# A hybrid block of gated linear attention, short convolution and feed-forward network

A Trainium2 kernel in Tile, and a series of changes to it. Each change is traced through the code, then its result is given.

The kernel runs 2048 rows as two halves of two 512-row blocks: norm and input projection, gated linear attention with a short convolution, output projection, then a gated feed-forward network and a final norm. Large products split each fp32 operand into a high and a low part and issue three matmuls; most are done by `unit`, a seven-product block scheme (Strassen-Winograd) over weight sums S1 to S4 and operand differences T1 to T4. Operands rotate through 28 `op` slots, weights through four `wq` slots, work tiles through the `t` and `b` tags, and PSUM through eight banks. Python generators in `background` and `ahead` interleave attention chunks, splits and norms with the products through `tick`. The framework orders engines and DMAs from the recorded accesses of each tile, DRAM scratch tiles included.

## The inputs

The reference program's inputs, by name, type and shape:

~~~text
x: float32 [1, 2048, 1024]
norm1_g: float32 [1, 1024]
w_in: float32 [1, 1024, 3088]
w_gate_up: float32 [1, 16, 256]
b_gate: float32 [1, 256]
gla_norm_g: float32 [1, 128]
conv_w: float32 [1, 3, 512]
w_out: float32 [1, 1024, 1024]
norm2_g: float32 [1, 1024]
w_ffn_gate: float32 [1, 1024, 2816]
w_ffn_up: float32 [1, 1024, 2816]
w_ffn_down: float32 [1, 2816, 1024]
norm_f_g: float32 [1024]
~~~

## The kernel

This version passes the check below.

~~~python
from contextlib import ExitStack
from collections import deque
from itertools import chain
import concourse.bass as bass
import concourse.tile as tile
from concourse import mybir
from concourse._compat import with_exitstack
from concourse.masks import make_identity
F32 = mybir.dt.float32
F32R = mybir.dt.float32r
U32 = mybir.dt.uint32
AF = mybir.ActivationFunctionType
ALU = mybir.AluOpType
PSUM = bass.MemoryType.PSUM
DRAM = bass.MemoryType.DRAM
P = 128
D = 1024
SEQ = 2048
PB = 512
NB = SEQ // PB
KD = D // P
PT = PB // P
HEADS = 4
DFF = 2816
NF = DFF // P
GROUPS = (0, 2, 5, 8)
LAST_GROUP = GROUPS[-1]
EPS = 1e-6
PRODUCTS = [
    ("A11", "B11"), ("S1", "T1"), ("S2", "T2"), ("A12", "B21"),
    ("S3", "T3"), ("S4", "B22"), ("A22", "T4"),
]
LATER = ("B21", "T3", "B22", "T4")
C_G1, C_G2, C_GF, C_BG, C_GN, C_CW = 0, 8, 16, 24, 26, 27
N_SMALL = 39
@with_exitstack
def tile_hymba_block(ctx, tc, x, xt, win, wa, wgu, wout, wffn, wdown, wdown_first, small, out):
    nc = tc.nc
    act, dve, pool, pe = nc.scalar, nc.vector, nc.gpsimd, nc.tensor
    def pool_of(name, bufs, **kw):
        return ctx.enter_context(tc.tile_pool(name=name, bufs=bufs, **kw))
    const = pool_of("const", 1)
    opp = pool_of("opp", 28)
    rawp = pool_of("rawp", 2)
    wqp = pool_of("wqp", 4)
    tp = pool_of("tp", 9)
    tiny = pool_of("tiny", 2)
    ps = pool_of("ps", 8, space=PSUM)
    dram = pool_of("dram", 1, space=DRAM)
    mixing = ExitStack()
    mixer = mixing.enter_context(tc.tile_pool(name="mixer", bufs=1))
    mtiny = mixing.enter_context(tc.tile_pool(name="mtiny", bufs=2))
    bx = [mixing.enter_context(tc.tile_pool(name="bx", bufs=11)), None]
    ident = mixer.tile([P, P], F32, name="ident")
    make_identity(nc, ident)
    ones = const.tile([P, P], F32, name="ones")
    dve.memset(ones[:], 1.0)
    mask = mixer.tile([P, 2, P], F32, name="mask")
    dve.memset(mask[:], 1.0)
    pool.affine_select(
        out=mask[:], in_=mask[:], compare_op=ALU.is_ge, fill=0.0, base=0,
        pattern=[[0, 2], [1, P]], channel_multiplier=-1,
    )
    one_t = ones[:, 0:1]
    sml = const.tile([P, N_SMALL], F32, name="sml")
    nc.sync.dma_start(sml[:], small)
    wgu_sb = mixer.tile([P, 256], F32, name="wgu_sb")
    wa_sb = mixer.tile([P, (KD + 1) * 64], F32R, name="wa_sb")
    dve.memset(wa_sb[:, KD * 64 :].bitcast(F32), 0.0)
    scores = mixer.tile([P, HEADS, P], F32, name="scores")
    dve.memset(scores[:], 0.0)
    carry = mixer.tile([P, HEADS, P], F32, name="carry")
    dve.memset(carry[:], 0.0)
    state = [mixer.tile([P, P], F32, name=f"state{i}") for i in range(2)]
    halo = mixer.tile([P, 4, 2], F32, name="halo")
    dve.memset(halo[:], 0.0)
    def scratch(name, n):
        return [
            [dram.tile([P, PB], F32, name=f"{name}{b}_{i}") for i in range(n)] for b in range(NB)
        ]
    s_kq, s_d, s_v, s_g = scratch("sk", 4), scratch("sd", 2), scratch("sv", 4), scratch("sg", 4)
    s_x1 = scratch("sx", KD)
    s_mix = [[dram.tile([P, 2, PB], F32, name=f"sm{b}_{k}") for k in range(4)] for b in range(NB)]
    s_gla = [dram.tile([P, HEADS, 2, PB], F32, name=f"sgla{b}") for b in range(NB)]
    s_act = [
        [
            {
                n: dram.tile([P, 2, PB], F32, name=f"sa{half}_{m}_{n}")
                for n in ("B11", "B12", "B21", "B22", "T1", "T2", "T3", "T4")
            }
            for m in range(NF // 2)
        ]
        for half in range(2)
    ]
    s_h2 = {n: [dram.tile([P, PB], F32, name=f"sf{n}_{k}") for k in range(4)] for n in LATER}
    s_h2p = {
        n: [dram.tile([P, 2, PB], F32, name=f"sh{n}_{k}") for k in range(4)] for _, n in PRODUCTS
    }
    s_h1 = {
        n: [dram.tile([P, 2, PB], F32, name=f"si{n}_{k}") for k in range(4)] for _, n in PRODUCTS
    }
    s_rb = [dram.tile([P, PB], F32, name=f"srb{b}") for b in range(NB)]
    def col(c):
        return sml[:, c : c + 1]
    def bank(name="mm"):
        return ps.tile([P, PB], F32, name=name, tag="mm")
    def tt(name):
        return tp.tile([P, PB], F32, name=name, tag="t")
    def bt(name, shape=(P, PB)):
        return bx[0].tile(list(shape), F32, name=name, tag="b")
    def load(dst, src):
        return nc.sync.dma_start(dst, src)
    def store(dst, src):
        return nc.sync.dma_start(dst, src)
    last_hi, raw_loads = [], []
    def split(src, hi, lo):
        last_hi[:] = [act.activation(hi, src, AF.Copy)]
        return dve.tensor_tensor(lo, src, hi.bitcast(F32), ALU.subtract)
    def rsqrt(y, v, l, y0):
        act.activation(l, v, AF.Ln)
        act.activation(y0, l, AF.Exp, scale=-0.5)
        dve.tensor_tensor(l, y0, y0, ALU.mult)
        dve.scalar_tensor_tensor(l, l, -0.5, v, ALU.mult, ALU.mult)
        dve.scalar_tensor_tensor(y, l, 1.5, y0, ALU.add, ALU.mult)
    def column_rstd(ssq, n, rb=None):
        rb = ssq if rb is None else rb
        tot = bank("tot")
        pe.matmul(tot[:], ones[:], ssq[:], start=True, stop=True)
        finish_rstd(rb, tot, n)
        return rb
    def finish_rstd(v, tot, n):
        l, y0 = bt("l"), bt("y0")
        dve.tensor_scalar(v[:], tot[:], 1.0 / n, EPS, ALU.mult, ALU.add)
        rsqrt(v[:], v[:], l[:], y0[:])
    background = []
    pace, ahead, hurry = [0], [], []
    def step():
        while background:
            try:
                next(background[0])
                return
            except StopIteration:
                background.pop(0)
    def tick():
        pace[0] += 1
        if pace[0] % 2 == 0 or hurry:
            step()
        elif ahead and pace[0] % 4 == 1:
            next(ahead[0], None)
    def unhurried():
        hurry.clear()
        yield
    def drain_background(until=lambda: False):
        while background and not until():
            step()
    def split_op(src):
        o = opp.tile([P, 2, PB], F32R, name="op", tag="op")
        split(src, o[:, 0, :], o[:, 1, :])
        return o
    def no_operands():
        return {b: [] for _, b in PRODUCTS}
    def combine(src, g, rb, put):
        order = [kj for k in range(4) for kj in ((k, 0), (k, 1), (k + 4, 1), (k + 4, 0))]
        ahead = deque()
        def fetch():
            if order:
                k, j = order.pop(0)
                h = bt("h")
                load(h[:], src(k, j))
                ahead.append((k, j, h))
        def quad():
            k, j, h = ahead.popleft()
            fetch()
            return scaled(col(g + k), rb[j], h)
        fetch()
        fetch()
        for k in range(4):
            b11 = quad()
            put("B11", k, b11)
            yield
            b12, t1 = quad(), bt("t1")
            pool.tensor_tensor(t1[:], b12[:], b11[:], ALU.subtract)
            put("T1", k, t1)
            yield
            b22 = quad()
            pool.tensor_tensor(t1[:], b22[:], t1[:], ALU.subtract)
            put("T2", k, t1)
            yield
            pool.tensor_tensor(b12[:], b22[:], b12[:], ALU.subtract)
            put("T3", k, b12)
            yield
            b21 = quad()
            put("B21", k, b21)
            yield
            pool.tensor_tensor(t1[:], b21[:], t1[:], ALU.subtract)
            put("T4", k, t1)
            yield
            put("B22", k, b22)
            yield
    def build_first(quad, w, later):
        ops = {b: [] for _, b in PRODUCTS}
        h, o = {}, {}
        quarters = ("A11", "A12"), ("A21", "A22")
        los = []
        for j in range(2):
            for r in range(2):
                o[r, j] = bank()
            for k in range(KD):
                with ExitStack() as stack:
                    if len(los) > 1:
                        stack.enter_context(tc.issue_after(los[-2].ins))
                    h[k, j] = quad(k, j)
                x = opp.tile([P, 2, PB], F32R, name="op", tag="op")
                los.append(split(h[k, j][:], x[:, 0, :], x[:, 1, :]))
                if (j, k) == (0, 3):
                    rbs[1] = column_rstd(later, D)
                name = ("B11", "B12")[j] if k < 4 else ("B21", "B22")[j]
                ops.setdefault(name, []).append(x)
                c = slice(k % 4 * P, (k % 4 + 1) * P)
                for r in range(2):
                    q = w[quarters[r][k // 4]]
                    pe.matmul(o[r, j][:], q[:, 0, c], x[:, 0, :], start=k == 0, stop=False)
                    pe.matmul(o[r, j][:], q[:, 0, c], x[:, 1, :], start=False, stop=False)
                    pe.matmul(o[r, j][:], q[:, 1, c], x[:, 0, :], start=False, stop=k == KD - 1)
        for k in range(4):
            t1 = bt("t1")
            b11, b12, b21, b22 = h[k, 0], h[k, 1], h[k + 4, 0], h[k + 4, 1]
            for n, y, a, b in (
                ("T1", t1, b12, b11), ("T2", t1, b22, t1), ("T3", b12, b22, b12), ("T4", t1, b21, t1)
            ):
                pool.tensor_tensor(y[:], a[:], b[:], ALU.subtract)
                ops[n].append(split_op(y[:]))
        return ops, [(r, j, o[r, j], True) for j in range(2) for r in range(2)]
    def weight_quarter(src):
        n = src.shape[-1]
        h = wqp.tile([P, 2, PB], F32R, name="wq", tag="wq")[:, :, 0:n]
        split(src, h[:, 0, :], h[:, 1, :])
        return h
    def raw_weights(src):
        n = src.shape[-1]
        raw = rawp.tile([P, 4 * PB], F32, name="raw", tag="raw")[:, 0 : 4 * n]
        raw = raw.rearrange("p (a n) -> p a n", a=4)
        raw_loads.append(load(raw, src))
        return raw
    def unit_weights(src):
        raw = raw_weights(src)
        n = src.shape[-1]
        a11, a12, a22, a21 = [raw[:, i, :] for i in range(4)]
        s1 = rawp.tile([P, PB], F32, name="s1", tag="s1", bufs=1)[:, 0:n]
        w = {"A11": weight_quarter(a11)}
        pool.tensor_tensor(s1, a21, a22, ALU.add)
        pool.tensor_tensor(a21, a11, a21, ALU.subtract)
        pool.tensor_tensor(a11, s1, a11, ALU.subtract)
        w["S1"] = weight_quarter(s1)
        w["S2"] = weight_quarter(a11)
        w["A12"] = weight_quarter(a12)
        w["S3"] = weight_quarter(a21)
        pool.tensor_tensor(a12, a12, a11, ALU.subtract)
        w["S4"] = weight_quarter(a12)
        w["A22"] = weight_quarter(a22)
        return w
    def product_step(o, w, op, k, first):
        n = len(op)
        c = slice(k * P, (k + 1) * P)
        wh, wl = w[:, 0, c], w[:, 1, c]
        xh, xl = op[k][:, 0, :], op[k][:, 1, :]
        pe.matmul(o[:], wh, xh, start=first and k == 0, stop=False, skip_group_check=True)
        pe.matmul(o[:], wh, xl, start=False, stop=False, skip_group_check=True)
        return pe.matmul(o[:], wl, xh, start=False, stop=k == n - 1, skip_group_check=True)
    def unit(src, ops):
        w = unit_weights(src)
        def mul(i, o=None):
            first = o is None
            o = bank() if first else o
            n, m = PRODUCTS[i]
            for k in range(len(ops[m])):
                product_step(o, w[n], ops[m], k, first)
            tick()
            return o
        def copied(name, o):
            t = tt(name)
            act.activation(t[:], o[:], AF.Copy)
            return t
        def plus(t, o):
            dve.tensor_tensor(t[:], o[:], t[:], ALU.add)
            return t
        oa = mul(0)
        c11 = copied("c11", oa)
        ob = mul(1)
        c22 = copied("c22", ob)
        mul(2, oa)
        c12 = copied("c12", oa)
        plus(c11, mul(3))
        mul(4, oa)
        plus(c22, oa)
        mul(5, ob)
        plus(c12, ob)
        mul(6, oa)
        return [(0, 0, c11, False), (1, 1, c22, False), (0, 1, c12, False), (1, 0, oa, True)]
    def settled(c, in_psum):
        if not in_psum:
            return c
        s = tt("c11")
        act.activation(s[:], c[:], AF.Copy)
        return s
    last_silu = []
    def silu(c, in_psum):
        s = tt("sg") if in_psum else c
        last_silu[:] = [act.activation(s[:], c[:], AF.Silu)]
        return s
    rbs = {}
    def row_stats(b):
        ssq = mtiny.tile([P, PT, 2], F32, name="ssq", tag="ssq")
        for t in range(PT):
            for e in range(2):
                xn = bt("xn")
                r0 = b * PB + t * P
                load(xn[:], x[r0 : r0 + P, e * PB : (e + 1) * PB])
                act.activation(xn[:], xn[:], AF.Square, accum_out=ssq[:, t, e : e + 1])
            yield
        v, l, y0 = [mtiny.tile([P, PT], F32, name=n, tag=n) for n in ("msq", "rl", "ry")]
        dve.tensor_tensor(v[:], ssq[:, :, 0], ssq[:, :, 1], ALU.add)
        dve.tensor_scalar(v[:], v[:], 1.0 / D, EPS, ALU.mult, ALU.add)
        rsqrt(v[:], v[:], l[:], y0[:])
        rb_ps = bank("rb_ps")
        for t in range(PT):
            rep = mtiny.tile([P, P], F32, name="rep", tag="rep")
            dve.tensor_copy(rep[:], v[:, t : t + 1].to_broadcast([P, P]))
            pe.transpose(rb_ps[:, t * P : (t + 1) * P], rep[:], ident[:])
        rb = bt("rb2")
        act.activation(rb[:], rb_ps[:], AF.Copy)
        store(s_rb[b][:], rb[:])
    raws, first_weights, last_load = {}, {}, []
    def first_stats():
        for j in range(2):
            for k in range(KD):
                h = bt("h") if j else tt("h")
                raws[j, k] = h
                last_load[:] = [load(h[:], xt[j, :, k, :])]
            if j == 0:
                raw = raw_weights(win[0])
        ssq = [tiny.tile([P, PB], F32, name="rb2", tag="rb") for _ in range(2)]
        for j in range(2):
            for k in range(KD):
                if k == 0:
                    act.activation(ssq[j][:], raws[j, k][:], AF.Square)
                else:
                    q = opp.tile([P, 2, PB], F32, name="q", tag="op")
                    act.activation(q[:, 0, :], raws[j, k][:], AF.Square)
                    add = pool if j else dve
                    add.tensor_tensor(ssq[j][:], ssq[j][:], q[:, 0, :], ALU.add)
            if j == 0:
                rbs[0] = column_rstd(ssq[0], D)
                for n, i in (("A11", 0), ("A21", 3), ("A12", 1), ("A22", 2)):
                    first_weights[n] = weight_quarter(raw[:, i, :])
        return ssq[1]
    def scaled(g, rb, h):
        dve.scalar_tensor_tensor(h[:], h[:], g, rb[:], ALU.mult, ALU.mult)
        return h
    def gate_weights():
        raw = bt("wa", (P, KD, 32))
        load(raw[:], wa)
        w = wa_sb[:, 0 : KD * 64].rearrange("p (k e c) -> p k e c", e=2, c=32)
        split(raw[:], w[:, :, 0, :], w[:, :, 1, :])
        yield
    def build_h(later):
        def quad(k, j):
            return scaled(col(C_G1 + k), rbs[j], raws[j, k])
        return build_first(quad, first_weights, later)
    def h1_ahead():
        rb = []
        for j in range(2):
            r = tiny.tile([P, PB], F32, name="rb2", tag="rb")
            load(r[:], s_rb[2 + j][:])
            rb.append(r)
        def put(n, k, h):
            hi, lo = [bx[0].tile([P, PB], F32R, name=e, tag="b") for e in ("hi", "lo")]
            split(h[:], hi[:], lo[:])
            for e, y in enumerate((hi, lo)):
                store(s_h1[n][k][:, e, :], y[:].bitcast(F32))
        yield from combine(lambda k, j: xt[2 + j, :, k, :], C_G1, rb, put)
    def load_pairs(src):
        ops = no_operands()
        for _, n in PRODUCTS:
            ops[n] = [load_pair(p) for p in src[n]]
        return ops
    def load_pair(src):
        o = opp.tile([P, 2, PB], F32R, name="op", tag="op")
        load(o[:].bitcast(F32), src[:])
        return o
    def gate(half, ops):
        for j, names in enumerate((("B11", "B21"), ("B11", "T1", "B22"))):
            a = bank("a_ps")
            for i, n in enumerate(names):
                k0 = 4 if n in ("B21", "B22") else 0
                for k in range(4):
                    w = wa_sb[:, (k0 + k) * 64 : (k0 + k) * 64 + P]
                    for e in range(2):
                        pe.matmul(
                            a[:], w, ops[n][k][:, e, :], start=(i, k, e) == (0, 0, 0),
                            stop=i == len(names) - 1 and k == 3 and e == 1,
                            skip_group_check=True,
                        )
            a_sb = bt("a_sb")
            act.activation(a_sb[:], a[:], AF.Copy)
            yield
            yield from forget_gate(2 * half + j, a_sb)
    def forget_gate(b, a_sb):
        em, dn, el = [
            mtiny.tile([P, 2, PT], F32, name=n, tag=n, bufs=4) for n in ("em", "dn", "el")
        ]
        for i in range(2):
            z = bank("z")
            pe.matmul(
                z[:], wgu_sb[0:64, i * P : (i + 1) * P], a_sb[0:64, :], start=True, stop=True
            )
            bg = col(C_BG + i)
            t1, t2 = bt("g1"), bt("g2")
            act.activation(t1[:], z[:], AF.Abs, bias=bg)
            dve.tensor_scalar(t2[:], z[:], bg, 0.0, ALU.add, ALU.min)
            act.activation(t1[:], t1[:], AF.Exp, scale=-1.0)
            act.activation(t1[:], t1[:], AF.Ln, bias=one_t)
            dve.tensor_tensor(t2[:], t2[:], t1[:], ALU.subtract)
            for t in range(PT):
                s = slice(t * P, (t + 1) * P)
                dve.tensor_tensor_scan(t1[:, s], ones[:], t2[:, s], 0.0, ALU.mult, ALU.add)
            bs = t1.rearrange("p (a b) -> p a b", b=P)
            dd = t2.rearrange("p (a b) -> p a b", b=P)
            act.activation(em[:, i, :], bs[:, :, 63], AF.Exp, scale=1.0 / 16.0)
            dve.tensor_tensor(dd, bs, bs[:, :, 63:64].to_broadcast([P, PT, P]), ALU.subtract)
            act.activation(el[:, i, :], dd[:, :, P - 1], AF.Exp, scale=1.0 / 16.0)
            dve.tensor_tensor(dn[:, i, :], em[:, i, :], el[:, i, :], ALU.mult)
            store(s_d[b][i][:], t2[:])
            yield
        decays[b] = em, dn, el
    def in_proj(half, ops, first):
        def units():
            for u in range(12):
                with ExitStack() as stack:
                    if half == 0 and u == 1:
                        stack.enter_context(tc.issue_after(last_load[0].ins))
                    yield first if u == 0 and first else unit(win[u], ops)
        units = units()
        for dst, i0 in ((s_kq, 0), (s_kq, 2), (s_v, 0), (s_v, 2)):
            for r, j, c, p in next(units):
                store(dst[2 * half + j][i0 + r][:], settled(c, p)[:])
        for i0 in (0, 2):
            for r, j, c, p in next(units):
                store(s_g[2 * half + j][i0 + r][:], silu(c, p)[:])
        background.append(gla_half(half))
        for i0 in (0, 2):
            cc = {(r, j): settled(c, p) for r, j, c, p in next(units)}
            ch = {(r, j): c for r, j, c, _ in next(units)}
            for r in range(2):
                i = i0 + r
                for j in range(2):
                    s = tp.tile([P, PB + 2], F32, name="u", tag="t")
                    dve.tensor_tensor(s[:, 2:], ch[r, j][:], cc[r, j][:], ALU.mult)
                    dve.tensor_copy(s[:, 0:2], halo[:, i, :])
                    dve.tensor_copy(halo[:, i, :], s[:, PB : PB + 2])
                    y = cc[r, j]
                    dve.tensor_scalar(y[:], s[:, 0:PB], col(C_CW + i), None, ALU.mult)
                    for n in (1, 2):
                        dve.scalar_tensor_tensor(
                            y[:], s[:, n : n + PB], col(C_CW + 4 * n + i), y[:], ALU.mult, ALU.add
                        )
            for r, j, c, _ in next(units):
                y = cc[r, j]
                dve.tensor_tensor(y[:], c[:], y[:], ALU.mult)
                hi = tp.tile([P, PB], F32R, name="hi", tag="t")
                split(y[:], hi[:], y[:].bitcast(F32R))
                dst = s_mix[2 * half + j][i0 + r]
                store(dst[:, 0, :], hi[:].bitcast(F32))
                store(dst[:, 1, :], y[:])
    def gla_half(half):
        chunks = [(b, t) for b in (2 * half, 2 * half + 1) for t in range(PT)]
        with tc.issue_after(last_silu[0].ins):
            tables = act.preload_act_table_set("natural_log_exp_and_others")
        with tc.issue_after(tables.ins):
            nxt = gla_load(*chunks[0])
        for n, (b, t) in enumerate(chunks):
            cur = nxt
            s = gla_scores(b, t, *cur)
            yield
            if n + 1 < len(chunks):
                nxt = gla_load(*chunks[n + 1])
            o = gla_outputs(b, t, *s)
            yield
            gla_finish(b, t, *o)
            done.add((b, t))
            yield
    decays = {}
    done = set()
    def gla_load(b, t):
        s = slice(t * P, (t + 1) * P)
        kq, e, vt, g = [bt(n, (P, 4, P)) for n in ("kq", "ee", "vt", "gt")]
        for dst, src in ((kq, s_kq[b]), (e[:, 2:4, :], s_d[b]), (vt, s_v[b]), (g, s_g[b])):
            for i, r in enumerate(src):
                load(dst[:, i, :], r[:, s])
        act.activation(e[:, 0:2, :], e[:, 2:4, :], AF.Exp, scale=-1.0 / 16.0)
        act.activation(e[:, 2:4, :], e[:, 2:4, :], AF.Exp, scale=1.0 / 16.0)
        dve.tensor_tensor(kq[:, 0:2, :], kq[:, 0:2, :], e[:, 0:2, :], ALU.mult)
        dve.scalar_tensor_tensor(
            kq[:, 2:4, :], kq[:, 2:4, :], 0.125, e[:, 2:4, :], ALU.mult, ALU.mult
        )
        return kq, e, vt, g
    def gla_scores(b, t, kq, kt, v, g):
        sc = [ps.tile([P, 2, P], F32, name="sc", tag="mm") for _ in range(2)]
        for i in range(2):
            for e in range(2):
                r = slice(64 * e, 64 * e + 64)
                pe.matmul(sc[e][:, i, :], kq[r, i, :], kq[r, 2 + i, :], start=True, stop=True)
        smv = scores.rearrange("p (i e) c -> p e i c", e=2)
        for e in range(2):
            dve.copy_predicated(smv[:, e], mask[:].bitcast(U32), sc[e][:])
        kt_ps = ps.tile([P, 2, P], F32, name="kt_ps", tag="mm")
        for i in range(2):
            pe.transpose(kt_ps[:, i, :], kq[:, i, :], ident[:])
        v_ps = ps.tile([P, HEADS, P], F32, name="v_ps", tag="mm")
        for h in range(HEADS):
            pe.transpose(v_ps[:, h, :], v[:, h, :], ident[:])
        act.activation(kt[:, 0:2, :], kt_ps[:], AF.Copy)
        act.activation(v[:], v_ps[:], AF.Copy)
        if b or t:
            em = decays[b][0]
            for h in range(HEADS):
                i, r = h // 2, slice(64 * (h % 2), 64 * (h % 2) + 64)
                act.activation(carry[r, h, :], state[i][r, :], AF.Copy, scale=em[r, i, t : t + 1])
        return kq, kt, v, g
    def gla_outputs(b, t, kq, kt, v, g):
        first = b == 0 and t == 0
        _, dn, el = decays[b]
        o = ps.tile([P, HEADS, P], F32, name="o_ps", tag="mm")
        for h in range(HEADS):
            pe.matmul(o[:, h, :], scores[:, h, :], v[:, h, :], start=True, stop=first)
            if not first:
                pe.matmul(o[:, h, :], kq[:, 2 + h // 2, :], carry[:, h, :], start=False, stop=True)
        if b < NB - 1 or t < PT - 1:
            kv = ps.tile([P, 2, P], F32, name="kv", tag="mm")
            for i in range(2):
                for e in range(2):
                    pe.matmul(
                        kv[64 * e : 64 * e + 64, i, :], kt[:, i, 64 * e : 64 * e + 64],
                        v[:, 2 * i + e, :], start=True, stop=True,
                    )
            for i in range(2):
                last = el[:, i, t : t + 1]
                if first:
                    dve.tensor_scalar(state[i][:], kv[:, i, :], last, None, ALU.mult)
                else:
                    kvs = mtiny.tile([P, P], F32, name="kvs", tag="kvs")
                    dve.tensor_scalar(kvs[:], kv[:, i, :], last, None, ALU.mult)
                    dve.scalar_tensor_tensor(
                        state[i][:], state[i][:], dn[:, i, t : t + 1], kvs[:], ALU.mult, ALU.add
                    )
        ssq, l, y0 = [mtiny.tile([P, HEADS], F32, name=n, tag=n) for n in ("hsq", "hl", "hy")]
        sq = mtiny.tile([P, P], F32, name="sq", tag="rep")
        for h in range(HEADS):
            act.activation(sq[:], o[:, h, :], AF.Square, accum_out=ssq[:, h : h + 1])
        dve.tensor_scalar(ssq[:], ssq[:], 1.0 / P, EPS, ALU.mult, ALU.add)
        rsqrt(ssq[:], ssq[:], l[:], y0[:])
        osb = bt("osb", (P, HEADS, P))
        rs = ssq[:].rearrange("p (h c) -> p h c", c=1).to_broadcast([P, HEADS, P])
        dve.tensor_tensor(osb[:], o[:], rs, ALU.mult)
        return osb, g
    def gla_finish(b, t, osb, g):
        ot = ps.tile([P, HEADS, P], F32, name="ot", tag="mm")
        for h in range(HEADS):
            pe.transpose(ot[:, h, :], osb[:, h, :], ident[:])
        dve.scalar_tensor_tensor(osb[:], ot[:], col(C_GN), g[:], ALU.mult, ALU.mult)
        split(osb[:], g[:].bitcast(F32R), osb[:].bitcast(F32R))
        for e, y in enumerate((g, osb)):
            store(s_gla[b][:, :, e, t * P : (t + 1) * P], y[:])
    def plain_weights(src, n):
        raw = rawp.tile([P, 4, PB], F32, name="raw", tag="raw")
        load(raw[:, 0:n, :], src)
        for i in range(n):
            h = weight_quarter(raw[:, i, :])
            for k in range(4):
                yield h[:, 0, k * P : (k + 1) * P], h[:, 1, k * P : (k + 1) * P]
    def sum_squares(ssq, y, first):
        if first:
            act.activation(ssq[:], y, AF.Square)
        else:
            q = tt("q")
            act.activation(q[:], y, AF.Square)
            pool.tensor_tensor(ssq[:], ssq[:], q[:], ALU.add)
    def build_mix(half):
        def pair(b, k):
            return load_pair(s_gla[b][:, k] if k < HEADS else s_mix[b][k - HEADS])
        return [[pair(2 * half + j, k) for j in range(2)] for k in range(KD)]
    def out_proj(half, ops, ahead=None, rest=None):
        ssq = []
        ws = chain.from_iterable(plain_weights(wout[u], 4) for u in range(4))
        for d0 in range(0, KD, 2):
            o = {(e, j): bank() for e in range(2) for j in range(2)}
            for k in range(KD):
                for e in range(2):
                    wh, wl = next(ws)
                    for j in range(2):
                        m = ops[k][j]
                        pe.matmul(o[e, j][:], wh, m[:, 0, :], start=k == 0, stop=False)
                        pe.matmul(o[e, j][:], wh, m[:, 1, :], start=False, stop=False)
                    for j in range(2):
                        pe.matmul(
                            o[e, j][:], wl, ops[k][j][:, 0, :], start=False, stop=k == KD - 1
                        )
                if k == 3:
                    ys = {}
                    for e in range(2):
                        for j in range(2):
                            ys[e, j] = tt("y")
                            load(ys[e, j][:], xt[2 * half + j, :, d0 + e, :])
                if half:
                    for _ in range(1 if d0 == KD - 2 else 2):
                        next(rest if d0 == KD - 2 else ahead, None)
                tick()
            if d0 == 0:
                ssq += [
                    tiny.tile([P, PB], F32, name=f"ssx{j}", tag=f"ssx{j}", bufs=1)
                    for j in range(2)
                ]
            for e in range(2):
                for j in range(2):
                    b, dt = 2 * half + j, d0 + e
                    y = ys[e, j]
                    dve.tensor_tensor(y[:], y[:], o[e, j][:], ALU.add)
                    store(s_x1[b][dt][:], y[:])
                    sum_squares(ssq[j], y[:], dt == 0)
        return ssq
    def h2_first(ssq, ops):
        for _ in range(6):
            yield
        rb = []
        for j in range(2):
            rb.append(tiny.tile([P, PB], F32, name="rb2", tag="rb"))
            column_rstd(ssq[j], D, rb[j])
            yield
        def put(n, k, h):
            if n in LATER:
                store(s_h2[n][k][:], h[:])
            else:
                ops[n].append(split_op(h[:]))
        yield from combine(lambda k, j: s_x1[j][k][:], C_G2, rb, put)
    def h2_rest(ops):
        hs = deque()
        order = [(n, k) for n in LATER for k in range(4)]
        def fetch():
            if order:
                n, k = order.pop(0)
                h = bt("h")
                load(h[:], s_h2[n][k][:])
                hs.append((n, h))
        for _ in range(4):
            fetch()
        while hs:
            for _ in range(2):
                n, h = hs.popleft()
                ops[n].append(split_op(h[:]))
                fetch()
            yield
    def h2_ahead(ssq):
        rb = []
        for j in range(2):
            for _ in range(2):
                yield
            rb.append(column_rstd(ssq[j], D))
        def put(n, k, h):
            store_split(s_h2p[n][k], h)
        yield from combine(lambda k, j: s_x1[2 + j][k][:], C_G2, rb, put)
    def load_h2():
        ops, loads = no_operands(), raw_loads[-2]
        for _, n in PRODUCTS:
            for k in range(4):
                o = opp.tile([P, 2, PB], F32R, name="op", tag="op")
                with tc.issue_after(loads.ins):
                    load(o[:].bitcast(F32), s_h2p[n][k][:])
                ops[n].append(o)
        return ops
    def ffn_up(half, ops):
        for m in range(NF // 2):
            us = unit(wffn[2 * m], ops)
            sg = {(r, j): silu(c, p) for r, j, c, p in us}
            for r, j, c, _ in unit(wffn[2 * m + 1], ops):
                s = sg[r, j]
                dve.tensor_tensor(s[:], c[:], s[:], ALU.mult)
            b11, b12, b21, b22 = [sg[r, j] for r in range(2) for j in range(2)]
            t1, t2, t3, t4 = [bt(n) for n in ("t1", "t2", "t3", "t4")]
            for y, p, q in ((t1, b12, b11), (t2, b22, t1), (t3, b22, b12), (t4, b21, t2)):
                pool.tensor_tensor(y[:], p[:], q[:], ALU.subtract)
            values = [("B11", b11), ("B21", b21), ("B22", b22)]
            if half == 1 and m >= LAST_GROUP:
                values.append(("B12", b12))
            values += [("T1", t1), ("T2", t2), ("T3", t3), ("T4", t4)]
            background.insert(0, split_later(s_act[half][m], values))
    def split_later(dst, values):
        for n, y in values:
            store_split(dst[n], y)
            yield
    def store_split(dst, y):
        o = bx[1].tile([P, 2, PB], F32R, name="so", tag="so")
        split(y[:], o[:, 0, :], o[:, 1, :])
        store(dst[:], o[:].bitcast(F32))
    def act_op(half, m, n):
        o = opp.tile([P, 2, PB], F32R, name="op", tag="op")
        load(o[:].bitcast(F32), s_act[half][m][n][:])
        return o
    def ffn_down(half):
        y = {}
        for u, m0 in enumerate(GROUPS):
            ms = range(m0, m0 + (3 if u else 2))
            last = m0 == LAST_GROUP
            if last:
                drain_background()
            ops = {n: [act_op(half, m, n) for m in ms] for _, n in PRODUCTS}
            if u == 0:
                for d in range(KD):
                    pair = opp.tile([P, 2, PB], F32, name="y", tag="op") if d < KD - 1 else None
                    for j in range(2):
                        y[d, j] = bt("y")[:] if pair is None else pair[:, j, :]
                        with tc.issue_after(raw_loads[-1].ins):
                            load(y[d, j], s_x1[2 * half + j][d][:])
            if last and half:
                begun = set()
                ssq = [
                    tiny.tile([P, PB], F32, name=f"ssx{j}", tag=f"ssx{j}", bufs=1) for j in range(2)
                ]
            for d0 in range(0, KD, 2):
                src = wdown[4 * u - 4 + d0 // 2] if u else wdown_first[d0 // 2]
                if last and half and d0 == KD - 2:
                    last_unit(src, ops, [act_op(half, m, "B12") for m in ms], y, ssq)
                    break
                for r, j, c, p in unit(src, ops):
                    yy = y[d0 + r, j]
                    eng = dve if p or last and half and r != j else pool
                    eng.tensor_tensor(yy, c[:], yy, ALU.add)
                    if last and half:
                        sum_squares(ssq[j], yy, j not in begun)
                        begun.add(j)
                    elif last:
                        store(s_x1[2 * half + j][d0 + r][:], yy)
        if half == 0:
            background.append(finish_later(half))
    def finish_later(half):
        for j in range(2):
            ssq = tiny.tile([P, PB], F32, name="ssx0", tag="ssx0", bufs=1)
            for d in range(KD):
                y = bt("y")
                load(y[:], s_x1[2 * half + j][d][:])
                yield
                sum_squares(ssq, y[:], d == 0)
            yield
            rb = column_rstd(ssq, D)
            for d in range(KD):
                y = bt("y")
                load(y[:], s_x1[2 * half + j][d][:])
                yield
                dve.scalar_tensor_tensor(y[:], y[:], col(C_GF + d), rb[:], ALU.mult, ALU.mult)
                store(out[2 * half + j, :, d, :], y[:])
    def last_unit(src, ops, b12, y, ssq):
        raw = raw_weights(src)
        w = [weight_quarter(raw[:, i, :]) for i in (0, 1, 3, 2)]
        columns = (ops["B11"], ops["B21"]), (b12, ops["B22"])
        with tc.issue_after(last_hi[0].ins):
            act.preload_act_table_set("natural_log_exp_and_others")
        def norm(j, qs):
            tot = bank("tot")
            for i, q in enumerate(qs):
                pe.matmul(tot[:], ones[:], q[:], start=i == 0, stop=i == len(qs) - 1)
            finish_rstd(qs[0], tot, D)
        def scale(j, rb):
            for d in range(KD):
                yy = y[d, j]
                if d % 3 == 1:
                    act.activation(yy, yy, AF.Copy, scale=col(C_GF + d))
                    pool.tensor_tensor(yy, yy, rb[:], ALU.mult)
                else:
                    dve.scalar_tensor_tensor(
                        yy, yy, col(C_GF + d), rb[:], ALU.mult, ALU.mult
                    )
                load(out[2 + j, :, d, :], yy)
        qs = [ssq[:1], ssq[1:]]
        for j in range(2):
            for r in range(2):
                o = bank()
                with ExitStack() as stack:
                    if j or r:
                        stack.enter_context(tc.issue_after(done.ins))
                    for i in range(2):
                        for k in range(len(b12)):
                            done = product_step(o, w[2 * r + i], columns[j][i], k, i == 0)
                yy = y[KD - 2 + r, j]
                dve.tensor_tensor(yy, o[:], yy, ALU.add)
                q = tt("q")
                act.activation(q[:], yy, AF.Square)
                qs[j].append(q)
                if j and not r:
                    norm(0, qs[0])
        norm(1, qs[1])
        for j in range(2):
            scale(j, qs[j][0])
    act.preload_act_table_set("natural_log_exp_and_others")
    later = first_stats()
    load(wgu_sb[:], wgu)
    ops, first = build_h(later)
    hurry.append(True)
    background.extend(
        [gate_weights(), gate(0, ops), row_stats(2), row_stats(3), unhurried(), h1_ahead()]
    )
    in_proj(0, ops, first)
    drain_background(lambda: len(background) < 2)
    ops = load_pairs(s_h1)
    background.append(gate(1, ops))
    in_proj(1, ops, None)
    drain_background(lambda: (1, PT - 1) in done)
    ssq = out_proj(0, build_mix(0))
    drain_background(lambda: (3, PT - 1) in done)
    h2 = no_operands()
    ssq = out_proj(1, build_mix(1), h2_first(ssq, h2), h2_rest(h2))
    ahead.append(h2_ahead(ssq))
    mixing.close()
    bx[:] = [
        ctx.enter_context(tc.tile_pool(name=n, bufs=bufs, reuse_waits="tile"))
        for n, bufs in (("fx", 11), ("fo", 3))
    ]
    for half in range(2):
        ffn_up(half, load_h2() if half else h2)
        ffn_down(half)
    drain_background()
_INS = ["x", "xt", "win", "wa", "wgu", "wout", "wffn", "wdown", "wdown_first", "small"]
_OUTS = [((NB, P, KD, PB), "float32")]
def _layout(i):
    import numpy as np
    c = np.ascontiguousarray
    x = np.asarray(i["x"])[0]
    w = np.asarray(i["w_in"])[0]
    q, k, v, g, a = 0, 256, 512, 1024, 1536
    cb, cc, ch = 1552, 2064, 2576
    def tiles(m, c0):
        return m[:, c0 : c0 + P].reshape(-1, P, P)
    def unit(m, c0, c1):
        t0, t1 = tiles(m, c0), tiles(m, c1)
        quads = [t0[:4], t0[4:], t1[4:], t1[:4]]
        return np.stack(quads).transpose(2, 0, 1, 3).reshape(P, 4, PB)
    win = [unit(w, s, s + P) for s in (k, q, v, v + 256, g, g + 256)]
    for i0 in (0, 256):
        win += [unit(w, s + i0, s + i0 + P) for s in (cc, ch, cb)]
    wa = np.zeros((P, KD, 32), w.dtype)
    wa[:, :, :16] = w[:, a : a + 16].reshape(KD, P, 16).transpose(1, 0, 2)
    wgu = np.zeros((4, 32, 256), w.dtype)
    wgu[:, :16] = np.asarray(i["w_gate_up"])[0]
    wg, wu = np.asarray(i["w_ffn_gate"])[0], np.asarray(i["w_ffn_up"])[0]
    ff = []
    for m in range(NF // 2):
        ff += [unit(s, 2 * m * P, (2 * m + 1) * P) for s in (wg, wu)]
    def stream(m, n, group):
        t = np.stack([tiles(m, d * P) for d in range(KD)])
        t = t.reshape(KD // group, group, -1, P, P).transpose(0, 2, 1, 3, 4).reshape(n, 16, P, P)
        return t.transpose(0, 2, 1, 3).reshape(n, P, 4, PB)
    wd = np.asarray(i["w_ffn_down"])[0]
    def down(m0, n):
        us = []
        for d0 in range(0, KD, 2):
            t0, t1 = [tiles(wd, (d0 + e) * P)[2 * m0 : 2 * (m0 + n)] for e in range(2)]
            us.append(np.stack([t0[0::2], t0[1::2], t1[1::2], t1[0::2]]))
        return np.stack(us).transpose(0, 3, 1, 2, 4).reshape(-1, P, 4, n * P)
    small = np.concatenate(
        [
            np.asarray(i["norm1_g"])[0].reshape(8, P),
            np.asarray(i["norm2_g"])[0].reshape(8, P),
            np.asarray(i["norm_f_g"]).reshape(8, P),
            np.asarray(i["b_gate"])[0].reshape(2, P),
            np.asarray(i["gla_norm_g"])[0].reshape(1, P),
            np.asarray(i["conv_w"])[0].reshape(12, P),
        ]
    ).T
    return {
        "x": c(x),
        "xt": c(x.reshape(NB, PB, KD, P).transpose(0, 3, 2, 1)),
        "win": c(np.stack(win)),
        "wa": wa,
        "wgu": wgu.reshape(P, 256),
        "wout": c(stream(np.asarray(i["w_out"])[0], 4, 2)),
        "wffn": c(np.stack(ff)),
        "wdown": c(np.concatenate([down(m0, 3) for m0 in (2, 5, 8)])),
        "wdown_first": c(down(0, 2)),
        "small": c(small),
    }
def kernel(**inputs):
    import numpy as _np
    import concourse.bacc as _bacc
    import concourse.tile as _tile
    from concourse import mybir as _mybir
    from concourse.bass_utils import run_bass_kernel_spmd as _run
    nc = _bacc.Bacc("TRN2", target_bir_lowering=False, num_devices=1)
    given = _layout(inputs)
    arrays, args = {}, []
    for name in _INS:
        a = given[name]
        arrays[f"in_{name}_dram"] = a
        args.append(
            nc.dram_tensor(
                f"in_{name}_dram", a.shape, _mybir.dt.from_np(a.dtype), kind="ExternalInput"
            ).ap()
        )
    for i, (shape, dtype) in enumerate(_OUTS):
        dt = _mybir.dt.from_np(_np.dtype(dtype))
        args.append(nc.dram_tensor(f"out_{i}_dram", shape, dt, kind="ExternalOutput").ap())
    with _tile.TileContext(nc, schedule_with_timeline_sim=True) as tc:
        tile_hymba_block(tc, *args)
    r = _run(nc, [arrays], core_ids=[0])
    o = r.results[0]["out_0_dram"]
    return o.transpose(0, 3, 2, 1).reshape(1, SEQ, D)
~~~

## The check

Each version is built for the chip and then run in the instruction-level simulator with its race detector on. The run must end, and the outputs must be finite and agree with the reference within bounds. A version can fail by a data race (a PSUM bank conflict among them), a semaphore race, a deadlock, NaN or inf, wrong values, a read of memory that it has not written, or a refusal by the build. The simulator fills memory that was never written with NaN and refuses most reads of bytes that still belong to an earlier tile. Tile gives a tile its slot at its first write; tiles of one tag take their slots in the order in which the code first writes them, while other ready work may be reordered; a deadlock over slots is found when the kernel is built.

## Change 1, to the kernel above

~~~diff
--- before.py
+++ after.py
@@ -27,10 +27,10 @@
 LAST_GROUP = GROUPS[-1]
 EPS = 1e-6
 PRODUCTS = [
-    ("A11", "B11"), ("S1", "T1"), ("S2", "T2"), ("A12", "B21"),
-    ("S3", "T3"), ("S4", "B22"), ("A22", "T4"),
+    ("A11", "B11"), ("S1", "T1"), ("S2", "T2"), ("S4", "B22"),
+    ("S3", "T3"), ("A12", "B21"), ("A22", "T4"),
 ]
-LATER = ("B21", "T3", "B22", "T4")
+LATER = ("B22", "T3", "B21", "T4")
 C_G1, C_G2, C_GF, C_BG, C_GN, C_CW = 0, 8, 16, 24, 26, 27
 N_SMALL = 39
 @with_exitstack
~~~

The change reorders `PRODUCTS` so that `("S4", "B22")` and `("A12", "B21")` trade positions, and reorders `LATER` to match, leaving `unit` and `unit_weights` as they are. Two things are to be checked: whether the products that `mul(3)` and `mul(5, ob)` now select belong to the sums held in `c11` and `c12`, and whether the four `wq` slots can rotate with `A12` split before `S4`.

`unit` picks products by index and adds each to a fixed sum. `c11` is copied from `oa` after `mul(0)`, so it holds A11·B11, and C11 is A11·B11 + A12·B21. `plus(c11, mul(3))` therefore needs A12·B21, but index 3 is now `("S4", "B22")`. `c12` holds A11·B11 + S2·T2 and `ob` holds S1·T1; C12 still needs S4·B22, but `mul(5, ob)` accumulates A12·B21. `c22` and the last `oa` use indices 0, 1, 2, 4 and 6 and stay right.

The `wq` tiles are first written A11, S1, S2, A12, S3, S4, A22. S3 takes the slot that `mul(0)` frees and S4 the one that `mul(1)` frees, both ahead of `mul(3)`. A22 follows `mul(2)`, and A12 keeps its slot until `mul(5)`. No wait closes a circle, so the program ends.

Every `unit` call thus exchanges one term between tiles (0, 0) and (0, 1). In `ffn_down`, `c11` goes straight into `y[d0, 0]`; with `d0 = 6` that is columns 768 to 895 of the first block. The output holds finite, wrong numbers.

Verdict: it gives wrong values.

Result: the version gave wrong values.

~~~text
output 0 (1, 2048, 1024): relative error 1.384e+00 (under 2e-2 is asked for); farthest at (0, 91, 812): -8.673749923706055 for 11.201196670532227
~~~

## Change 2, to the kernel above

~~~diff
--- before.py
+++ after.py
@@ -62,6 +62,8 @@
         pattern=[[0, 2], [1, P]], channel_multiplier=-1,
     )
     one_t = ones[:, 0:1]
+    eps = const.tile([P, 1], F32, name="eps")
+    dve.memset(eps[:], EPS)
     sml = const.tile([P, N_SMALL], F32, name="sml")
     nc.sync.dma_start(sml[:], small)
     wgu_sb = mixer.tile([P, 256], F32, name="wgu_sb")
@@ -119,6 +121,8 @@
     def rsqrt(y, v, l, y0):
         act.activation(l, v, AF.Ln)
         act.activation(y0, l, AF.Exp, scale=-0.5)
+        newton(y, v, l, y0)
+    def newton(y, v, l, y0):
         dve.tensor_tensor(l, y0, y0, ALU.mult)
         dve.scalar_tensor_tensor(l, l, -0.5, v, ALU.mult, ALU.mult)
         dve.scalar_tensor_tensor(y, l, 1.5, y0, ALU.add, ALU.mult)
@@ -128,10 +132,12 @@
         pe.matmul(tot[:], ones[:], ssq[:], start=True, stop=True)
         finish_rstd(rb, tot, n)
         return rb
-    def finish_rstd(v, tot, n):
+    def finish_rstd(v, tot, n, rb=None):
         l, y0 = bt("l"), bt("y0")
+        act.activation(l[:], tot[:], AF.Ln, bias=eps[:], scale=1.0 / n)
+        act.activation(y0[:], l[:], AF.Exp, scale=-0.5)
         dve.tensor_scalar(v[:], tot[:], 1.0 / n, EPS, ALU.mult, ALU.add)
-        rsqrt(v[:], v[:], l[:], y0[:])
+        newton((v if rb is None else rb)[:], v[:], l[:], y0[:])
     background = []
     pace, ahead, hurry = [0], [], []
     def step():
@@ -267,7 +273,7 @@
         pe.matmul(o[:], wh, xh, start=first and k == 0, stop=False, skip_group_check=True)
         pe.matmul(o[:], wh, xl, start=False, stop=False, skip_group_check=True)
         return pe.matmul(o[:], wl, xh, start=False, stop=k == n - 1, skip_group_check=True)
-    def unit(src, ops):
+    def unit(src, ops, into=None):
         w = unit_weights(src)
         def mul(i, o=None):
             first = o is None
@@ -277,25 +283,27 @@
                 product_step(o, w[n], ops[m], k, first)
             tick()
             return o
-        def copied(name, o):
-            t = tt(name)
+        def copied(name, o, at):
+            t = tt(name) if into is None else into[at]
             act.activation(t[:], o[:], AF.Copy)
             return t
         def plus(t, o):
             dve.tensor_tensor(t[:], o[:], t[:], ALU.add)
             return t
         oa = mul(0)
-        c11 = copied("c11", oa)
+        c11 = copied("c11", oa, (0, 0))
         ob = mul(1)
-        c22 = copied("c22", ob)
+        c22 = copied("c22", ob, (1, 1))
         mul(2, oa)
-        c12 = copied("c12", oa)
+        c12 = copied("c12", oa, (0, 1))
         plus(c11, mul(3))
         mul(4, oa)
         plus(c22, oa)
         mul(5, ob)
         plus(c12, ob)
         mul(6, oa)
+        if into is not None:
+            copied("c21", oa, (1, 0))
         return [(0, 0, c11, False), (1, 1, c22, False), (0, 1, c12, False), (1, 0, oa, True)]
     def settled(c, in_psum):
         if not in_psum:
@@ -478,17 +486,21 @@
             tables = act.preload_act_table_set("natural_log_exp_and_others")
         with tc.issue_after(tables.ins):
             nxt = gla_load(*chunks[0])
+        o = None
         for n, (b, t) in enumerate(chunks):
             cur = nxt
             s = gla_scores(b, t, *cur)
             yield
+            if o is not None:
+                gla_finish(*chunks[n - 1], *o)
+                yield
             if n + 1 < len(chunks):
                 nxt = gla_load(*chunks[n + 1])
             o = gla_outputs(b, t, *s)
             yield
-            gla_finish(b, t, *o)
-            done.add((b, t))
-            yield
+        gla_finish(b, t, *o)
+        done.add((b, t))
+        yield
     decays = {}
     done = set()
     def gla_load(b, t):
@@ -763,23 +775,24 @@
         columns = (ops["B11"], ops["B21"]), (b12, ops["B22"])
         with tc.issue_after(last_hi[0].ins):
             act.preload_act_table_set("natural_log_exp_and_others")
-        def norm(j, qs):
-            tot = bank("tot")
-            for i, q in enumerate(qs):
-                pe.matmul(tot[:], ones[:], q[:], start=i == 0, stop=i == len(qs) - 1)
-            finish_rstd(qs[0], tot, D)
+        def gain(d, j):
+            act.activation(y[d, j], y[d, j], AF.Copy, scale=col(C_GF + d))
+        def norm(j, q):
+            tot, rb = bank("tot"), bank("rb")
+            pe.matmul(tot[:], ones[:], ssq[j][:], start=True, stop=False)
+            pe.matmul(tot[:], ones[:], q[:], start=False, stop=True)
+            finish_rstd(ssq[j], tot, D, rb)
+            act.activation(ssq[j][:], rb[:], AF.Copy)
+            return rb
         def scale(j, rb):
             for d in range(KD):
-                yy = y[d, j]
-                if d % 3 == 1:
-                    act.activation(yy, yy, AF.Copy, scale=col(C_GF + d))
-                    pool.tensor_tensor(yy, yy, rb[:], ALU.mult)
-                else:
-                    dve.scalar_tensor_tensor(
-                        yy, yy, col(C_GF + d), rb[:], ALU.mult, ALU.mult
-                    )
-                load(out[2 + j, :, d, :], yy)
-        qs = [ssq[:1], ssq[1:]]
+                eng, by = (pool, ssq[j]) if d in (2, 5) else (dve, rb)
+                eng.tensor_tensor(y[d, j], y[d, j], by[:], ALU.mult)
+                store(out[2 + j, :, d, :], y[d, j])
+        for d in range(KD - 2):
+            for j in range(2):
+                gain(d, j)
+        q, rbs = {}, []
         for j in range(2):
             for r in range(2):
                 o = bank()
@@ -791,14 +804,16 @@
                             done = product_step(o, w[2 * r + i], columns[j][i], k, i == 0)
                 yy = y[KD - 2 + r, j]
                 dve.tensor_tensor(yy, o[:], yy, ALU.add)
-                q = tt("q")
-                act.activation(q[:], yy, AF.Square)
-                qs[j].append(q)
+                q[j] = tt("q")
+                act.activation(q[j][:], yy, AF.Square)
+                gain(KD - 2 + r, j)
+                if not r:
+                    pool.tensor_tensor(ssq[j][:], ssq[j][:], q[j][:], ALU.add)
                 if j and not r:
-                    norm(0, qs[0])
-        norm(1, qs[1])
+                    rbs.append(norm(0, q[0]))
+        rbs.append(norm(1, q[1]))
         for j in range(2):
-            scale(j, qs[j][0])
+            scale(j, rbs[j])
     act.preload_act_table_set("natural_log_exp_and_others")
     later = first_stats()
     load(wgu_sb[:], wgu)
~~~

The change computes the rstd logarithm straight from PSUM with an `eps` bias, adds an optional `into` to `unit`, delays `gla_finish` by one chunk, and reworks `last_unit`. Two things are to be checked: whether `ssq[j]` and `q[j]` together hold every ungained square when `norm` reads them, and whether each delayed `gla_finish` gets its own chunk's `osb` and `g` before `done` releases `build_mix`.

Before `last_unit`, `sum_squares` has put d = 0 to 5 into `ssq[j]`; each of these squares reads `y[d, j]` before `gain(d, j)`, which rewrites those bytes and is ordered behind it. In the product loop the square of `y[KD - 2 + r, j]` also precedes its `gain`. At r = 0 the pool adds `q[j]`, d = 6, to `ssq[j]`; at r = 1 `q[j]` is rebound to d = 7. `norm(0, q[0])` is called at j = 1, r = 0, and `norm(1, q[1])` after the loop, so `tot` sums eight ungained squares. `rb` is a PSUM bank, which GpSimd cannot read ("PSUM — Partial Sum Buffer" in the Trainium skill); for `d in (2, 5)` the pool reads `ssq[j]`, the copy of `rb`.

`o` is rebound by `gla_outputs` only after `gla_finish(*chunks[n - 1], *o)` has used it, and `o is None` skips n = 0. Earlier `osb` and `gt`, whose finish comes first, with four current tiles, four next and the new `osb` make at most 11 of 11 `b` slots. The last chunk is finished after the loop, so all 16 `s_gla` stores are traced before `done` gains (1, 3) or (3, 3), the only keys tested.

Verdict: it passes the check.

Result: the version passed the check.

## Change 3, on top of change 2

~~~diff
--- before.py
+++ after.py
@@ -725,13 +725,6 @@
             if last:
                 drain_background()
             ops = {n: [act_op(half, m, n) for m in ms] for _, n in PRODUCTS}
-            if u == 0:
-                for d in range(KD):
-                    pair = opp.tile([P, 2, PB], F32, name="y", tag="op") if d < KD - 1 else None
-                    for j in range(2):
-                        y[d, j] = bt("y")[:] if pair is None else pair[:, j, :]
-                        with tc.issue_after(raw_loads[-1].ins):
-                            load(y[d, j], s_x1[2 * half + j][d][:])
             if last and half:
                 begun = set()
                 ssq = [
@@ -739,6 +732,19 @@
                 ]
             for d0 in range(0, KD, 2):
                 src = wdown[4 * u - 4 + d0 // 2] if u else wdown_first[d0 // 2]
+                if u == 0:
+                    for d in (d0, d0 + 1):
+                        if d < KD - 1:
+                            pair = opp.tile([P, 2, PB], F32, name="y", tag="op")
+                        for j in range(2):
+                            y[d, j] = pair[:, j, :] if d < KD - 1 else bt("y")[:]
+                    unit(src, ops, {(r, j): y[d0 + r, j] for r in range(2) for j in range(2)})
+                    continue
+                xs = []
+                if u < 3:
+                    for d in (d0, d0 + 1):
+                        xs.append((y[d, u - 1], bt("x1")))
+                        load(xs[-1][1][:], s_x1[2 * half + u - 1][d][:])
                 if last and half and d0 == KD - 2:
                     last_unit(src, ops, [act_op(half, m, "B12") for m in ms], y, ssq)
                     break
@@ -751,6 +757,8 @@
                         begun.add(j)
                     elif last:
                         store(s_x1[2 * half + j][d0 + r][:], yy)
+                for yy, x1 in xs:
+                    pool.tensor_tensor(yy, x1[:], yy, ALU.add)
         if half == 0:
             background.append(finish_later(half))
     def finish_later(half):
~~~

The change has the first down-projection group write its results directly into the `y` accumulators through `into`, and adds the `s_x1` residual during the next two groups. Two things are to be checked: whether the `op` and `b` slots that `y` takes at its first writes become free without a circular wait, and whether each `y[d, j]` receives its residual exactly once, before `s_x1` is overwritten.

Group 0 loads 2 × 7 = 14 operands, and seven `pair` tiles make 21 of 28 `op` slots; their predecessors' last readers are earlier matmuls of `ffn_up`. Group 1 loads 21: seven slots are free, and 14 come from group 0, whose matmuls need nothing of group 1. In `b`, `y[7, 0]` and `y[7, 1]` hold two of eleven slots, two `x1` tiles last for one unit, and `finish_later` needs at most three. The at most ten splits left over from `ffn_up` fit the 14 steps of group 0's 28 ticks. No circle closes.

Through `into`, `c11`, `c22` and `c12` write three of the four keys, and `copied("c21", oa, (1, 0))` after `mul(6, oa)` writes the fourth, so group 1 reads only written accumulators. Group 1 then adds `s_x1[2 * half][d]` to `y[d, 0]`, and group 2 adds `s_x1[2 * half + 1][d]` to `y[d, 1]`. Four `d0` steps cover eight d, so sixteen residuals are added once each. In `ffn_down`, only the last group, u = 3, stores to `s_x1`, behind those loads.

Verdict: it passes the check.

Result: the version passed the check.

## Change 4, to the kernel above

~~~diff
--- before.py
+++ after.py
@@ -27,10 +27,10 @@
 LAST_GROUP = GROUPS[-1]
 EPS = 1e-6
 PRODUCTS = [
-    ("A11", "B11"), ("S1", "T1"), ("S2", "T2"), ("A12", "B21"),
-    ("S3", "T3"), ("S4", "B22"), ("A22", "T4"),
+    ("A11", "B11"), ("S2", "T2"), ("S1", "T1"), ("S3", "T3"),
+    ("A12", "B21"), ("A22", "T4"), ("S4", "B22"),
 ]
-LATER = ("B21", "T3", "B22", "T4")
+LATER = ("T3", "B21", "T4", "B22")
 C_G1, C_G2, C_GF, C_BG, C_GN, C_CW = 0, 8, 16, 24, 26, 27
 N_SMALL = 39
 @with_exitstack
@@ -192,7 +192,7 @@
             b21 = quad()
             put("B21", k, b21)
             yield
-            pool.tensor_tensor(t1[:], b21[:], t1[:], ALU.subtract)
+            pool.tensor_tensor(t1[:], t1[:], b21[:], ALU.subtract)
             put("T4", k, t1)
             yield
             put("B22", k, b22)
@@ -251,13 +251,13 @@
         pool.tensor_tensor(s1, a21, a22, ALU.add)
         pool.tensor_tensor(a21, a11, a21, ALU.subtract)
         pool.tensor_tensor(a11, s1, a11, ALU.subtract)
+        w["S2"] = weight_quarter(a11)
         w["S1"] = weight_quarter(s1)
-        w["S2"] = weight_quarter(a11)
+        w["S3"] = weight_quarter(a21)
         w["A12"] = weight_quarter(a12)
-        w["S3"] = weight_quarter(a21)
+        w["A22"] = weight_quarter(a22)
         pool.tensor_tensor(a12, a12, a11, ALU.subtract)
         w["S4"] = weight_quarter(a12)
-        w["A22"] = weight_quarter(a22)
         return w
     def product_step(o, w, op, k, first):
         n = len(op)
@@ -269,34 +269,30 @@
         return pe.matmul(o[:], wl, xh, start=False, stop=k == n - 1, skip_group_check=True)
     def unit(src, ops):
         w = unit_weights(src)
-        def mul(i, o=None):
-            first = o is None
-            o = bank() if first else o
+        o = [None] * 7
+        def mul(i, bank_of=None):
+            o[i] = bank() if bank_of is None else o[bank_of]
             n, m = PRODUCTS[i]
             for k in range(len(ops[m])):
-                product_step(o, w[n], ops[m], k, first)
+                product_step(o[i], w[n], ops[m], k, bank_of is None)
             tick()
-            return o
-        def copied(name, o):
-            t = tt(name)
-            act.activation(t[:], o[:], AF.Copy)
-            return t
-        def plus(t, o):
-            dve.tensor_tensor(t[:], o[:], t[:], ALU.add)
-            return t
-        oa = mul(0)
-        c11 = copied("c11", oa)
-        ob = mul(1)
-        c22 = copied("c22", ob)
-        mul(2, oa)
-        c12 = copied("c12", oa)
-        plus(c11, mul(3))
-        mul(4, oa)
-        plus(c22, oa)
-        mul(5, ob)
-        plus(c12, ob)
-        mul(6, oa)
-        return [(0, 0, c11, False), (1, 1, c22, False), (0, 1, c12, False), (1, 0, oa, True)]
+        mul(0)
+        p1 = tt("p1")
+        act.activation(p1[:], o[0][:], AF.Copy)
+        mul(1)
+        u2 = tt("u2")
+        dve.tensor_tensor(u2[:], o[1][:], p1[:], ALU.add)
+        mul(2)
+        mul(3, 1)
+        dve.tensor_tensor(p1[:], o[1][:], p1[:], ALU.add)
+        c22 = tt("c22")
+        dve.tensor_tensor(c22[:], o[2][:], p1[:], ALU.add)
+        mul(4, 0)
+        mul(5)
+        dve.tensor_tensor(p1[:], p1[:], o[5][:], ALU.subtract)
+        mul(6, 2)
+        dve.tensor_tensor(u2[:], u2[:], o[2][:], ALU.add)
+        return [(0, 0, o[0], True), (1, 1, c22, False), (1, 0, p1, False), (0, 1, u2, False)]
     def settled(c, in_psum):
         if not in_psum:
             return c
@@ -686,7 +682,7 @@
                 dve.tensor_tensor(s[:], c[:], s[:], ALU.mult)
             b11, b12, b21, b22 = [sg[r, j] for r in range(2) for j in range(2)]
             t1, t2, t3, t4 = [bt(n) for n in ("t1", "t2", "t3", "t4")]
-            for y, p, q in ((t1, b12, b11), (t2, b22, t1), (t3, b22, b12), (t4, b21, t2)):
+            for y, p, q in ((t1, b12, b11), (t2, b22, t1), (t3, b22, b12), (t4, t2, b21)):
                 pool.tensor_tensor(y[:], p[:], q[:], ALU.subtract)
             values = [("B11", b11), ("B21", b21), ("B22", b22)]
             if half == 1 and m >= LAST_GROUP:
@@ -721,7 +717,6 @@
                         with tc.issue_after(raw_loads[-1].ins):
                             load(y[d, j], s_x1[2 * half + j][d][:])
             if last and half:
-                begun = set()
                 ssq = [
                     tiny.tile([P, PB], F32, name=f"ssx{j}", tag=f"ssx{j}", bufs=1) for j in range(2)
                 ]
@@ -735,8 +730,7 @@
                     eng = dve if p or last and half and r != j else pool
                     eng.tensor_tensor(yy, c[:], yy, ALU.add)
                     if last and half:
-                        sum_squares(ssq[j], yy, j not in begun)
-                        begun.add(j)
+                        sum_squares(ssq[j], yy, d0 == 0 and r == j)
                     elif last:
                         store(s_x1[2 * half + j][d0 + r][:], yy)
         if half == 0:
~~~

The change reorders the seven products, regroups the sums in `unit`, subtracts the `T4` product, reverses `T4` in `combine` and `ffn_up`, and replaces the `begun` test. Two things are to be checked: whether every builder of `ops["T4"]`, `build_first` included, produces the sign that subtracting `o[5]` requires, and whether `d0 == 0 and r == j` selects the first `sum_squares` call for each `ssq[j]`.

`dve.tensor_tensor(p1[:], p1[:], o[5][:], ALU.subtract)` starts from `p1` = A11·B11 + S2·T2 + S3·T3 and takes away A22·T4. C21 needs A22·(B21 − T2) added, so T4 must now be T2 − B21. `combine` computes `t1[:], b21[:]` in that order, and `ffn_up` uses `(t4, t2, b21)`. `build_first` still lists `("T4", t1, b21, t1)`, which is B21 − T2. Its `ops` feed `in_proj(0, ops, first)`, where units 1 to 11 therefore produce a C21 that is off by 2·A22·(B21 − T2).

The returned order is (0, 0), (1, 1), (1, 0), (0, 1). For j = 0 the first entry has r = 0, and for j = 1 it has r = 1, so `d0 == 0 and r == j` marks exactly the first write of each `ssq[j]`. The later entries have r different from j and add. This place holds.

Tile (1, 0) belongs to block 0, rows 0 to 511. Its wrong values reach `s_kq[0][3]`, the v and g tiles and the convolution, and from there attention and the output. Nothing is unwritten or stuck; the numbers are simply wrong.

Verdict: it gives wrong values.

Result: the version gave wrong values.

~~~text
output 0 (1, 2048, 1024): relative error 7.017e-01 (under 2e-2 is asked for); farthest at (0, 379, 662): -15.55864429473877 for 4.513203144073486
~~~

## Change 5, on top of change 3

~~~diff
--- before.py
+++ after.py
@@ -491,16 +491,13 @@
             cur = nxt
             s = gla_scores(b, t, *cur)
             yield
-            if o is not None:
-                gla_finish(*chunks[n - 1], *o)
-                yield
             if n + 1 < len(chunks):
                 nxt = gla_load(*chunks[n + 1])
             o = gla_outputs(b, t, *s)
             yield
-        gla_finish(b, t, *o)
-        done.add((b, t))
-        yield
+            gla_finish(b, t, *o)
+            done.add((b, t))
+            yield
     decays = {}
     done = set()
     def gla_load(b, t):
~~~

The change moves `gla_finish` and `done.add` back inside the chunk loop of `gla_half`, so each chunk is finished right after its own `gla_outputs` rather than during the next chunk. Two things are to be checked: whether the eleven `b` slots hold the current chunk's tiles, the next chunk's loads and `osb` together, and whether `done` gains the last chunk only after all its `s_gla` stores are issued.

`gla_load` takes four `b` tiles: `kq`, `ee`, `vt` and `gt`. An iteration begins with the current chunk's four, `gla_load(*chunks[n + 1])` makes eight, and `osb` in `gla_outputs` makes nine of eleven. `kq`, `ee` and `vt` are last read in `gla_outputs`. `gla_finish` then uses `gt` and `osb` and stores them, before the next `gla_load`. Five slots return per chunk through instructions that need no later `b` tile, and `step` advances only `background[0]`, so the generators behind it take no `b` tiles meanwhile. The slots suffice.

`done.add((b, t))` follows `gla_finish(b, t, *o)`, with `o` fresh from the same chunk's `gla_outputs`; the leftover `o = None` is overwritten before use. Each finish traces two stores, so by (1, 3) or (3, 3), last in `chunks`, all 16 of the half are traced. `drain_background(lambda: (1, PT - 1) in done)` and its (3, PT − 1) twin precede the `build_mix` loads. The Trainium skill's "DMA: Bandwidth & Descriptors" says only a completion semaphore orders two DMAs; the framework sees the earlier stores to each `s_gla[b]` and makes the load wait.

Verdict: it passes the check.

Result: the version passed the check.
